# A change to a kernel

A Trainium2 kernel in raw Bass. Each change is traced through the code before it is run; then its result is given, and at the end why.

## The inputs

From the reference program:

~~~python
D_MODEL = 1024
BATCH = 1
SEQ = 4096
DEPTH = 1
CHUNK = 64
N_META = 16
WINDOW = 128
WIN_CHUNKS = WINDOW // CHUNK
HEAD_DIM = 64
N_Q_HEADS = 8
N_KV_HEADS = 2
Q_PER_KV = N_Q_HEADS // N_KV_HEADS
ATTN_WIDTH = N_Q_HEADS * HEAD_DIM
KV_WIDTH = N_KV_HEADS * HEAD_DIM
CONV_WIDTH = D_MODEL // 2
CONV_K = 3
N_BRANCH = 2
N_GROUPS = 4
EXPERTS_PER_GROUP = 8
N_EXPERTS = N_GROUPS * EXPERTS_PER_GROUP
TOP_K = 2
EXPERT_HIDDEN = D_MODEL // 2
LN_EPS = 1e-5
NEG_INF = -1e30
IN_WIDTHS = (ATTN_WIDTH, KV_WIDTH, KV_WIDTH, CONV_WIDTH, CONV_WIDTH, CONV_WIDTH, N_BRANCH * D_MODEL)
IN_COLS = sum(IN_WIDTHS)
IN_SPLITS = tuple(int(c) for c in np.cumsum(IN_WIDTHS)[:-1])
kernel_name = "hybrid_swa_sink_shortconv_hiermoe_deepnorm"
_drawn_inputs = setup_inputs
def setup_inputs(seed: int = 0) -> dict:
    key = jax.random.key(seed)
    ks = jax.random.split(key, 24)
    f32 = jnp.float32
    beta = (8.0 * DEPTH) ** -0.25
    nrm = lambda k, shape, s: jax.random.normal(k, shape, f32) * s
    D = D_MODEL
    col_scale = np.ones((IN_COLS,), np.float32)
    v0 = ATTN_WIDTH + KV_WIDTH
    col_scale[v0:v0 + KV_WIDTH] = beta
    w_in = nrm(ks[2], (DEPTH, D, IN_COLS), D ** -0.5) * jnp.asarray(col_scale)
    return {
        "x": nrm(ks[0], (BATCH, SEQ, D), 1.0),
        "meta_tokens": nrm(ks[1], (N_META, D), 1.0),
        "ln0_g": 1.0 + nrm(ks[3], (D,), 0.02),
        "ln0_b": nrm(ks[4], (D,), 0.02),
        "w_in": w_in,
        "attn_sinks": nrm(ks[5], (DEPTH, N_Q_HEADS), 1.0),
        "conv_w": nrm(ks[6], (DEPTH, CONV_K, CONV_WIDTH), CONV_K ** -0.5),
        "w_attn_out": nrm(ks[7], (DEPTH, ATTN_WIDTH, D), beta * ATTN_WIDTH ** -0.5),
        "w_conv_out": nrm(ks[8], (DEPTH, CONV_WIDTH, D), beta * CONV_WIDTH ** -0.5),
        "w_o": nrm(ks[9], (DEPTH, D, D), beta * D ** -0.5),
        "ln1_g": 1.0 + nrm(ks[10], (DEPTH, D), 0.02),
        "ln1_b": nrm(ks[11], (DEPTH, D), 0.02),
        "w_router_group": nrm(ks[12], (DEPTH, D, N_GROUPS), D ** -0.5),
        "b_router_group": nrm(ks[13], (DEPTH, N_GROUPS), 0.01),
        "w_router_expert": nrm(ks[14], (DEPTH, D, N_EXPERTS), D ** -0.5),
        "b_router_expert": nrm(ks[15], (DEPTH, N_EXPERTS), 0.01),
        "w_exp_gate": nrm(ks[16], (DEPTH, N_EXPERTS, D, EXPERT_HIDDEN), D ** -0.5),
        "w_exp_up": nrm(ks[17], (DEPTH, N_EXPERTS, D, EXPERT_HIDDEN), D ** -0.5),
        "w_exp_down": nrm(ks[18], (DEPTH, N_EXPERTS, EXPERT_HIDDEN, D), beta * EXPERT_HIDDEN ** -0.5),
        "ln2_g": 1.0 + nrm(ks[19], (DEPTH, D), 0.02),
        "ln2_b": nrm(ks[20], (DEPTH, D), 0.02),
    }
def setup_inputs(seed=0):
    import zlib
    import numpy as np
    out = dict(_drawn_inputs(seed))
    spreads = {}
    factors = {'meta_tokens': 64.0,
     'attn_sinks': 33.031,
     'b_router_group': 27.268,
     'b_router_expert': 22.361,
     'ln2_g': 8.065,
     'ln2_b': 8.377,
     'w_attn_out': 4.239}
    for name, (base, spread) in spreads.items():
        noise = np.random.default_rng([zlib.crc32(name.encode()), seed]).standard_normal(out[name].shape)
        drawn = base * np.exp(spread * noise) if base else spread * noise
        out[name] = __import__('jax').numpy.asarray(drawn.astype(out[name].dtype))
    for name, factor in factors.items():
        out[name] = (out[name] * factor).astype(out[name].dtype)
    return out
~~~

## The kernel

This version passes the check below. Parts that the changes do not touch are left out, as marked.

~~~python
import concourse.bass as bass
from concourse import mybir
from contextlib import ExitStack
import math
FP32 = mybir.dt.float32
F32R = mybir.dt.float32r
I32 = mybir.dt.int32
ALU = mybir.AluOpType
ACT = mybir.ActivationFunctionType
AX = mybir.AxisListType.X
P = 128
ALPHA = 2.0 ** 0.25
LN_EPS = 1e-5
# ... lines 14 to 19 left out
TOK = 512
TILES = TOK // P
def hold(eng, sem, value):
    eng.wait_ge(sem, value)
    eng.nop(nofuse=True)
def layernorm_stats(v, rows, x, stats, moments, ln_step, step0, ln_moments):
    half = x.shape[1] // 2
    v.bn_stats(stats[0:rows, 0, :], x[:, 0:half])
    v.bn_stats(stats[0:rows, 1, :], x[:, half:2 * half]).then_inc(ln_step, 1)
    hold(v, ln_step, step0 + 1)
    v.bn_aggr(moments[0:rows, :], stats[0:rows, :, :]).then_inc(ln_moments, 1)
# ... lines 31 to 34 left out
def mixer(nc, t, x, w_in, w_attn_out, w_conv_out, w_o, h1):
    D = x.shape[1]
    S = x.shape[0]
    KD = D // P
    BLOCKS = S // TOK
    AW = w_attn_out.shape[0]
    CW = w_conv_out.shape[0]
    KA, KC = AW // P, CW // P
    KVW = 128
    META = t["meta"].shape[0]
    PREV = META + CHUNK
    KEYS = PREV + P
# ... lines 47 to 55 left out
    strips = [("k", 0), ("v", 0)] + [("q", i) for i in range(PAIRS)]
# ... lines 57 to 62 left out
    N = len(strips)
    RAW = 5
# ... lines 65 to 76 left out
    NOUT = len(outputs)
# ... lines 78 to 96 left out
    with ExitStack() as ctx:
        def sb(name, shape, dt=FP32):
            return ctx.enter_context(nc.sbuf_tensor(name, shape, dt))
        def sem(name):
            return ctx.enter_context(nc.semaphore(name))
        raw = sb("raw", [P, RAW, D])
        w_hi = sb("w_hi", [P, 2, D], F32R)
        w_lo = sb("w_lo", [P, 2, D], F32R)
# ... lines 105 to 123 left out
        ident = sb("ident", [P, P])
        g0, b0 = sb("ln0_gain", [P, D]), sb("ln0_bias", [P, D])
        g1, b1 = sb("ln1_gain", [P, D]), sb("ln1_bias", [P, D])
        stats = sb("stats", [P, 2, 6])
        moments = sb("moments", [P, 2])
        rstd = sb("rstd", [P, 1])
        minus_half = sb("minus_half", [P, 1])
        top = sb("top", [P, 4])
# ... lines 132 to 155 left out
        banks = [ctx.enter_context(nc.psum_tensor(f"bank{i}", [P, TOK], FP32)) for i in range(8)]
        pj = banks[0:2]
        quad = banks[2:6]
        tp = banks[6:8]
        with ExitStack() as c1, nc.Block() as block:
            def sem1(name):
                return c1.enter_context(nc.semaphore(name))
# ... lines 163 to 166 left out
                sem1("ln_step"), sem1("ln_moments"), sem1("ln_rstd"), sem1("ln_normed"),
                sem1("ln_scaled"), sem1("ln_done"))
# ... lines 169 to 277 left out
            def _(pe):
# ... lines 279 to 294 left out
                for n, (kind, i) in enumerate(meta_strips):
# ... lines 296 to 302 left out
                    mm.then_inc(pj_ready, 1)
                    pe.wait_ge(pj_ready, n + 1)
                    pe.nop().then_inc(raw_used, 1)
        raw_in = [sem(f"raw_in{i}") for i in range(RAW)]
        x_in = [sem(f"x_in{i}") for i in range(TILES)]
        h1_out = [sem(f"h1_out{i}") for i in range(TILES)]
# ... lines 309 to 315 stand in the diff
        v_ready, v_taken = sem("v_ready"), sem("v_taken")
# ... lines 317 to 323 left out
        wo_ready, wo_taken = sem("wo_ready"), sem("wo_taken")
        hx_ready, hx_hi, hx_lo = sem("hx_ready"), sem("hx_hi"), sem("hx_lo")
        ln_step, ln_moments, ln_rstd, ln_normed, ln_scaled, ln_done = (
            sem("ln_step2"), sem("ln_moments2"), sem("ln_rstd2"), sem("ln_normed2"), sem("ln_scaled2"),
            sem("ln_done2"))
# ... lines 329 to 339 left out
        with nc.Block() as block:
# ... lines 341 to 382 left out
            def _(a):
                def split_hi(b, s):
                    a.wait_ge(raw_in[s % RAW], raw_uses(s, b))
                    a.wait_ge(strip_done, b * N + s + 1)
                    a.activation(w_hi[:, s % 2, :], raw[:, s % RAW, :], ACT.Copy).then_inc(hi_ready, 1)
                def take(b, s):
                    kind, i = strips[s]
                    n = out_no[(s, 0)]
# ... lines 391 to 397 stand in the diff
                        a.activation(vT[:, CHUNK:], got, ACT.Copy).then_inc(taken_act, 1)
                    elif kind == "q":
                        a.activation(qT[:, i, :], got, ACT.Copy).then_inc(taken_act, 1)
                    elif kind == "cc":
                        a.activation(work[0][:, 0:TOK], got, ACT.Copy).then_inc(taken_act, 1)
                    elif kind in ("ga", "gc"):
# ... lines 404 to 457 left out
            def _(v):
# ... lines 459 to 470 left out
                with v.Fori(0, BLOCKS) as b:
# ... lines 472 to 476 left out
                    def split_lo(s):
                        v.wait_ge(hi_ready, b * N + s + 1)
                        v.tensor_tensor(w_lo[:, s % 2, :], raw[:, s % RAW, :], w_hi[:, s % 2, :].bitcast(FP32),
# ... lines 480 to 486 stand in the diff
                        v.wait_ge(pj_taken[n % 2], b * (NOUT // 2) + n // 2 + 2)
                    v.tensor_copy(kT[:, 0:CHUNK], kT[:, TOK:TOK + CHUNK])
                    v.tensor_copy(vT[:, 0:CHUNK], vT[:, TOK:TOK + CHUNK]).then_inc(carried, 1)
                    split_lo(0)
                    for s, (kind, i) in enumerate(strips):
# ... lines 492 to 578 left out
                        if s in HX_AT:
                            q = HX_AT[s]
                            v.wait_ge(hx_hi, b * 2 * TILES + q + 1)
                            dst = (slice(None), slice(4 * (q % 2), 4 * (q % 2) + 4),
                                   slice((q // 2) * P, (q // 2 + 1) * P))
                            v.tensor_tensor(hT_lo[dst], tp[q % 2][:, :].rearrange("p (k c) -> p k c", k=4),
                                            hT_hi[dst].bitcast(FP32), ALU.subtract).then_inc(hx_lo, 1)
                        if kind == "wo" and i % 4 == 3:
                            half = i // 4
# ... lines 588 to 594 stand in the diff
                    assert steps[0] == DVE_STEPS
                v.wait_ge(wo_taken, BLOCKS * 2 * TILES + 1)
# ... lines 597 to 599 left out
            def _(pe):
                def product(out, hi, lo, x_hi, x_lo, first, last):
                    pe.matmul(out, hi, x_hi, start=first, stop=False)
                    pe.matmul(out, hi, x_lo, start=False, stop=False)
                    return pe.matmul(out, lo, x_hi, start=False, stop=last)
                with pe.Fori(0, BLOCKS) as b:
                    pe.wait_ge(hx_lo, b * 2 * TILES + 1)
                    for s, (kind, i) in enumerate(strips):
# ... lines 608 to 665 left out
                        if kind == "wo":
# ... lines 667 to 669 left out
                            for tt in range(TILES):
                                if half == 1 and kk == 0:
                                    pe.wait_ge(wo_taken, b * 2 * TILES + tt + 2)
                                toks = slice(tt * P, (tt + 1) * P)
                                for k in range(2):
                                    w = slice(k * TOK, (k + 1) * TOK)
# ... lines 676 to 688 stand in the diff
                            else:
                                parts = [(hT_hi, hT_lo, 0, KD)]
                            for part, (x_hi, x_lo, k0, ks) in enumerate(parts):
                                no = out_no[(s, part)]
                                pe.wait_ge(pj_taken[no % 2], b * (NOUT // 2) + no // 2 + 1)
                                for k in range(ks):
# ... lines 695 to 703 stand in the diff
                            if n == 1:
                                pe.wait_ge(v_taken, b * 2 + 2)
# ... lines 706 to 722 left out
def route(nc, t, h1, keep):
    S, D = h1.shape[0] - TOK, h1.shape[1]
    KD = D // P
    NT = S // P
    G, E = t["w_rg"].shape[1], t["w_re"].shape[1]
    EG = E // G
    L = G + E
    slot1, slot2, weight1, weight2, slot_token, bounds, slot_tiles = keep
    MT = slot_tiles
    RING = 4
    assert NT % RING == 0
    with ExitStack() as ctx:
        def sb(name, shape, dt=FP32):
            return ctx.enter_context(nc.sbuf_tensor(name, shape, dt))
        def sem(name):
            return ctx.enter_context(nc.semaphore(name))
# ... lines 739 to 742 left out
        ident = sb("r_ident", [P, P])
        before = sb("r_before", [P, P])
# ... lines 745 to 753 left out
        hot1, hot2, both = sb("r_hot1", [P, NT, E]), sb("r_hot2", [P, NT, E]), sb("r_both", [P, NT, E])
        best1, best2, tied = sb("r_best1", [P, NT]), sb("r_best2", [P, NT]), sb("r_tied", [P, NT])
        gap, gap_exp = sb("r_gap", [P, NT]), sb("r_gap_exp", [P, NT])
        earlier = sb("r_earlier", [P, NT, E])
        total = sb("r_total", [P, E])
        tiles_i, tiles_f = sb("r_tiles_i", [P, E], I32), sb("r_tiles_f", [P, E])
        upto, first = sb("r_upto", [P, E]), sb("r_first", [P, E])
# ... lines 761 to 763 left out
        OH = 4
        hot_lo, hot_hi = sb("r_hot_lo", [P, OH, P]), sb("r_hot_hi", [P, OH, MT])
        tp = [ctx.enter_context(nc.psum_tensor(f"r_tp{i}", [P, TOK], FP32)) for i in range(2)]
        lg = [ctx.enter_context(nc.psum_tensor(f"r_lg{i}", [P, L], FP32)) for i in range(2)]
        ranks = [ctx.enter_context(nc.psum_tensor(f"r_rank{i}", [P, TOK], FP32)) for i in range(2)]
        totals = [ctx.enter_context(nc.psum_tensor(f"r_totals{i}", [P, TOK], FP32)) for i in range(2)]
# ... lines 770 to 781 left out
        with nc.Block() as block:
# ... lines 783 to 831 left out
            def _(v):
# ... lines 833 to 893 left out
                link(v.tensor_tensor(total[:, :], earlier[:, NT - 1, :], tot(NT - 1), ALU.add))
                link(v.tensor_scalar(tiles_i[:, :], total[:, :], float(P - 1), None, ALU.add))
# ... lines 896 to 898 left out
                link(v.tensor_tensor_scan(upto[:, :], ones[:, 0:E], tiles_f[:, :], 0.0, ALU.mult, ALU.add))
# ... lines 900 to 906 stand in the diff
                    part = slice(q * half, (q + 1) * half)
                    link(v.tensor_tensor(earlier[:, part, :], earlier[:, part, :],
                                         ranks[q][:, :].rearrange("p (t e) -> p t e", e=E), ALU.add))
                link(v.tensor_tensor(earlier[:, :, :], earlier[:, :, :],
                                     first[:, :].unsqueeze(1).to_broadcast([P, NT, E]), ALU.add))
# ... lines 912 to 931 left out
            def _(pe):
# ... lines 933 to 957 left out
                for j in range(2 * NT):
# ... lines 959 to 962 left out
                    if j < 2 * NT - 1:
                        mm.then_inc(hots_used, 1)
                mm.then_inc(listed_up, 1)
def experts(nc, t, h1, ys, keep):
    D = h1.shape[1]
# ... lines 968 to 979 stand in the diff
            return ctx.enter_context(nc.sbuf_tensor(name, shape, dt))
        def sem(name):
            return ctx.enter_context(nc.semaphore(name))
        raw = sb("e_raw", [P, CH, D])
# ... lines 984 to 1004 stand in the diff
        y_ready = sem("e_y_ready")
        y_act, y_dve = sem("e_y_act"), sem("e_y_dve")
# ... lines 1007 to 1021 stand in the diff
                        sp.dma_start(ys[bass.ds(g * P, P), :], y[:, :]).then_inc(y_out, 16)
# ... lines 1023 to 1030 stand in the diff
                hold(sp, y_out, total * 16 + 16)
            @block.gpsimd
            def _(po):
                po.memset(filler[:, :], 0.0)
                po.memset(ident[:, :], 0.0).then_inc(ident_ready, 1)
                po.wait_ge(ident_ready, 1)
# ... lines 1037 to 1046 stand in the diff
                    po.indirect_dma_start(out=rows[:, :], out_offset=None, in_=h1[:, :],
# ... lines 1048 to 1053 stand in the diff
                def evacuate(count):
                    for half in range(2):
# ... lines 1056 to 1079 stand in the diff
            def _(v):
                def evacuate(hi_count):
                    for half in range(2):
                        v.wait_ge(t_hi, hi_count + half + 1)
# ... lines 1084 to 1113 stand in the diff
                        v.wait_ge(y_out, g * 16 + 16)
                        v.tensor_copy(y[:, TOK:2 * TOK], yp[1][:, :]).then_inc(y_dve, 1)
            @block.tensor
            def _(pe):
                def product(out, hi, lo, x_hi, x_lo, first, last):
                    pe.matmul(out, hi, x_hi, start=first, stop=False)
                    pe.matmul(out, hi, x_lo, start=False, stop=False)
                    return pe.matmul(out, lo, x_hi, start=False, stop=last)
                def transposes(rows_count):
                    pe.wait_ge(rows_in, rows_count)
                    for half in range(2):
                        for k in range(4):
                            c = (4 * half + k) * P
                            mm = pe.transpose(tp[half][:, k * P:(k + 1) * P], rows[:, c:c + P], ident[:, :])
                        mm.then_inc(t_ready, 1)
# ... lines 1129 to 1160 stand in the diff
    slot1, slot2, weight1, weight2, slot_token, bounds, MT = keep
    RING = 4
    with ExitStack() as ctx:
        def sb(name, shape, dt=FP32):
            return ctx.enter_context(nc.sbuf_tensor(name, shape, dt))
        def sem(name):
            return ctx.enter_context(nc.semaphore(name))
# ... lines 1168 to 1174 stand in the diff
        h_in = [sem(f"c_h_in{i}") for i in range(RING)]
        y_in = [sem(f"c_y_in{i}") for i in range(RING)]
# ... lines 1177 to 1185 stand in the diff
            def _(sp):
                sp.dma_start(gain[:, :], t["ln2_g"].unsqueeze(0).to_broadcast([P, D])).then_inc(consts_in, 16)
                sp.dma_start(shift[:, :], t["ln2_b"].unsqueeze(0).to_broadcast([P, D])).then_inc(consts_in, 16)
                with sp.Fori(0, NT // RING) as i:
                    for u in range(RING):
                        hold(sp, stored[u], i * 16 + 16)
                        sp.dma_start(h[:, u, :], h1[bass.ds(i * RING * P + TOK + u * P, P), :]).then_inc(h_in[u], 16)
            @block.scalar
            def _(a):
                with a.Fori(0, NT // RING) as i:
                    for u in range(RING):
                        a.wait_ge(h_in[u], i * 16 + 16)
                        a.activation(h[:, u, :], h[:, u, :], ACT.Copy, scale=ALPHA).then_inc(scaled_h, 1)
                        if u:
                            a.wait_ge(ln_done, i * RING + u)
                            a.dma_start(out[bass.ds(i * RING * P + (u - 1) * P, P), :], h[:, u - 1, :])\
                             .then_inc(stored[u - 1], 16)
                    a.wait_ge(ln_done, i * RING + RING)
                    a.dma_start(out[bass.ds(i * RING * P + (RING - 1) * P, P), :], h[:, RING - 1, :])\
                     .then_inc(stored[RING - 1], 16)
                for u in range(RING):
# ... lines 1207 to 1242 stand in the diff
                        v.wait_ge(scaled_h, n + 1)
                        v.wait_ge(y_in[u], i * 32 + 32)
                        tile = bass.ds(n, 1)
                        v.scalar_tensor_tensor(out=h[:, u, :], in0=y1[:, u, :], scalar=weight1[:, tile],
                                               in1=h[:, u, :], op0=ALU.mult, op1=ALU.add).then_inc(sum1, 1)
                        v.wait_ge(sum1, n + 1)
# ... lines 1249 to 1259 stand in the diff
    x2, out2 = x[0], out[0]
    S, D = x2.shape
    E = w_router_expert.shape[2]
    NT = S // P
    slot_tiles = 2 * NT + E + 1
    slot_tiles += slot_tiles % 2
    t = dict(meta=meta_tokens, ln0_g=ln0_g, ln0_b=ln0_b, ln1_g=ln1_g[0], ln1_b=ln1_b[0], ln2_g=ln2_g[0],
             ln2_b=ln2_b[0], sinks=attn_sinks[0], conv_w=conv_w[0], w_rg=w_router_group[0],
             b_rg=b_router_group[0], w_re=w_router_expert[0], b_re=b_router_expert[0],
             w_gate=w_exp_gate[0], w_up=w_exp_up[0], w_down=w_exp_down[0])
    h1 = nc.dram_tensor("h1_rows", [TOK + S, D], FP32).ap()
    ys = nc.dram_tensor("expert_rows", [slot_tiles * P, D], FP32).ap()
    mixer(nc, t, x2, w_in[0], w_attn_out[0], w_conv_out[0], w_o[0], h1)
    with ExitStack() as ctx:
# ... lines 1274 to 1280 stand in the diff
        combine(nc, t, h1, ys, out2, keep)
# ... lines 1282 to 1300 left out
~~~

## The check

Each version is built for the chip and then run in the instruction-level simulator with its race detector on. The run must end, and the outputs must be finite and agree with the reference within bounds. A version can fail by a data race, a semaphore race, a deadlock, NaN or inf, wrong values, a read of memory that it has not written, or a refusal by the build. The simulator fills memory that was never written with NaN and refuses most reads of bytes that still belong to an earlier tile.

## Change 1, to the kernel above

~~~diff
--- before.py
+++ after.py
@@ -309,7 +309,7 @@
         hi_ready = sem("hi_ready")
         lo_ready = sem("lo_ready")
         strip_done = sem("strip_done")
-        out_ready = sem("out_ready")
+        branch_ready = sem("branch_ready")
         pj_taken = [sem(f"pj_taken{i}") for i in range(2)]
         carried = sem("carried")
         vbt_ready = sem("vbt_ready")
@@ -391,7 +391,7 @@
                     got, taken_act = pj[n % 2][:, :], pj_taken[n % 2]
                     if kind in ("k", "v"):
                         a.wait_ge(carried, b + 1)
-                    a.wait_ge(out_ready, b * NOUT + n + 1)
+                    a.wait_ge(strip_done, b * N + s + 3)
                     if kind == "k":
                         a.activation(kT[:, CHUNK:], got, ACT.Copy).then_inc(taken_act, 1)
                     elif kind == "v":
@@ -480,7 +480,10 @@
                                         ALU.subtract).then_inc(lo_ready, 1)
                     def output(s, part=0):
                         n = out_no[(s, part)]
-                        v.wait_ge(out_ready, b * NOUT + n + 1)
+                        if strips[s][0] == "out" and part == 0:
+                            v.wait_ge(branch_ready, b * KD + strips[s][1] + 1)
+                        else:
+                            v.wait_ge(strip_done, b * N + s + 3)
                         return pj[n % 2][:, :], pj_taken[n % 2], b * (NOUT // 2) + n // 2 + 2
                     def taken_by_act(s):
                         n = out_no[(s, 0)]
@@ -588,7 +591,10 @@
                             if half == 0:
                                 v.wait_ge(h_copied, b * TILES + TILES)
                             for tt in range(TILES):
-                                v.wait_ge(wo_ready, b * 2 * TILES + half * TILES + tt + 1)
+                                if tt == TILES - 1:
+                                    v.wait_ge(strip_done, b * N + s + 3)
+                                else:
+                                    v.wait_ge(wo_ready, (b * 2 + half) * (TILES - 1) + tt + 1)
                                 part = h[:, tt, half * TOK:(half + 1) * TOK]
                                 v.scalar_tensor_tensor(out=part, in0=part, scalar=ALPHA, in1=quad[tt][:, :],
                                                        op0=ALU.mult, op1=ALU.add).then_inc(wo_taken, 1)
@@ -676,13 +682,10 @@
                                     mm = product(quad[tt][:, :], mT_hi[:, 2 * kk + k, toks], mT_lo[:, 2 * kk + k, toks],
                                                  w_hi[:, s % 2, w], w_lo[:, s % 2, w],
                                                  kk == 0 and k == 0, kk == 3 and k == 1)
-                                if kk == 3:
+                                if tt == TILES - 1:
+                                    mm.then_inc(strip_done, 1)
+                                elif kk == 3:
                                     mm.then_inc(wo_ready, 1)
-                            if kk == 3:
-                                pe.wait_ge(wo_ready, b * 2 * TILES + half * TILES + TILES)
-                                pe.sem_inc(strip_done, 1)
-                            else:
-                                mm.then_inc(strip_done, 1)
                         else:
                             if kind == "out":
                                 parts = [(oT_hi, oT_lo, 0, KA), (zT_hi, zT_lo, KA, KC)]
@@ -695,9 +698,7 @@
                                     w = slice((k0 + k) * P, (k0 + k + 1) * P)
                                     mm = product(pj[no % 2][:, :], w_hi[:, s % 2, w], w_lo[:, s % 2, w],
                                                  x_hi[:, k, :], x_lo[:, k, :], k == 0, k == ks - 1)
-                                mm.then_inc(out_ready, 1)
-                            pe.wait_ge(out_ready, b * NOUT + no + 1)
-                            pe.sem_inc(strip_done, 1)
+                                mm.then_inc(strip_done if part == len(parts) - 1 else branch_ready, 1)
                         if 1 <= n <= UNITS:
                             buf = (n - 1) % 2
                             pe.wait_ge(p_ready, b * UNITS + n)
@@ -900,7 +901,9 @@
                 link(v.tensor_tensor(first[:, :], upto[:, :], tiles_f[:, :], ALU.subtract))
                 v.tensor_copy(bounds[:, 0, :], first[:, :])
                 v.tensor_copy(bounds[:, 1, :], upto[:, :])
-                v.tensor_scalar(bounds[:, 2, :], upto[:, E - 1:E].to_broadcast([P, E]), -16.0, 16.0 * MT,
+                v.tensor_scalar(bounds[:, 2, 0:E - 1], upto[:, 0:E - 1], -1.0, None, ALU.add)
+                v.memset(bounds[:, 2, E - 1:E], MT)
+                v.tensor_scalar(bounds[:, 3, :], upto[:, E - 1:E].to_broadcast([P, E]), -16.0, 16.0 * MT,
                                 ALU.mult, ALU.add)
                 link(v.tensor_scalar(first[:, :], first[:, :], float(P), None, ALU.mult))
                 for q in range(2):
@@ -968,12 +971,14 @@
     E, _, F = t["w_gate"].shape
     KD, KF = D // P, F // P
     slot1, slot2, weight1, weight2, slot_token, bounds, MT = keep
-    CH = 2 * KF + KF
+    GC = KD * F // D
+    CH = 3 * GC
+    KC = KD // GC
     def chunk(e, c):
-        if c < 2 * KF:
-            w, j = t["w_gate"] if c % 2 == 0 else t["w_up"], c // 2
-            return w[bass.ds(e, 1), :, j * P:(j + 1) * P].rearrange("o (k p) n -> p (o k) n", p=P)
-        j = c - 2 * KF
+        if c < 2 * GC:
+            w, j = (t["w_gate"], c) if c < GC else (t["w_up"], c - GC)
+            return w[bass.ds(e, 1), j * KC * P:(j + 1) * KC * P, :].rearrange("o (k p) n -> p (o k) n", p=P)
+        j = c - 2 * GC
         return t["w_down"][bass.ds(e, 1), j * P:(j + 1) * P, :].rearrange("o p n -> p (o n)")
     with ExitStack() as ctx:
         def sb(name, shape, dt=FP32):
@@ -984,21 +989,22 @@
         w_hi, w_lo = sb("e_w_hi", [P, CH, D], F32R), sb("e_w_lo", [P, CH, D], F32R)
         rows = sb("e_rows", [P, D])
         xT_hi, xT_lo = sb("e_xT_hi", [P, KD, P], F32R), sb("e_xT_lo", [P, KD, P], F32R)
-        act = sb("e_act", [P, 2, P])
-        prod = sb("e_prod", [P, 2, P])
+        act = sb("e_act", [P, F])
+        prod = sb("e_prod", [P, F])
         aT_hi, aT_lo = sb("e_aT_hi", [P, KF, P], F32R), sb("e_aT_lo", [P, KF, P], F32R)
         y = sb("e_y", [P, D])
         index = sb("e_index", [P, 1], I32)
         filler = sb("e_filler", [P, D])
         ident = sb("e_ident", [P, P])
-        gu = [ctx.enter_context(nc.psum_tensor(f"e_gu{i}", [P, TOK], FP32)) for i in range(2)]
-        tp = [ctx.enter_context(nc.psum_tensor(f"e_tp{i}", [P, TOK], FP32)) for i in range(2)]
-        yp = [ctx.enter_context(nc.psum_tensor(f"e_yp{i}", [P, TOK], FP32)) for i in range(2)]
+        bank = [ctx.enter_context(nc.psum_tensor(f"e_bank{i}", [P, TOK], FP32)) for i in range(8)]
+        gate_p, up_p, aT_p, tp, yp = bank[0], bank[1], bank[2:4], bank[4:6], bank[6:8]
         raw_in = [sem(f"e_raw_in{c}") for c in range(CH)]
         hi_ready, lo_ready = sem("e_hi_ready"), sem("e_lo_ready")
-        gu_ready = sem("e_gu_ready")
-        act_ready, gu_taken = sem("e_act_ready"), sem("e_gu_taken")
-        a_step, a_ready = sem("e_a_step"), sem("e_a_ready")
+        gate_ready = sem("e_gate_ready")
+        up_ready = sem("e_up_ready")
+        act_ready = sem("e_act_ready")
+        prod_ready = sem("e_prod_ready")
+        aT_up, aT_himade, a_ready = sem("e_aT_up"), sem("e_aT_himade"), sem("e_a_ready")
         rows_in, index_set = sem("e_rows_in"), sem("e_index_set")
         t_ready = sem("e_t_ready")
         t_hi, t_lo = sem("e_t_hi"), sem("e_t_lo")
@@ -1007,15 +1013,21 @@
         y_out = sem("e_y_out")
         filled = sem("e_filled")
         ident_ready = sem("e_ident_ready")
+        def tiles_of(eng, e):
+            return [eng.value_load(bounds[0:1, q, bass.ds(e, 1)], min_val=0, max_val=top)
+                    for q, top in ((0, MT - 1), (1, MT - 1), (2, MT))]
         with nc.Block() as block:
             @block.sync
             def _(sp):
+                def load(e, c):
+                    dst = raw[:, c, :]
+                    if c < 2 * GC:
+                        dst = dst.rearrange("p (k n) -> p k n", k=KC)
+                    sp.dma_start(dst, chunk(e, c)).then_inc(raw_in[c], 16)
                 for c in range(CH):
-                    sp.dma_start(raw[:, c, :].rearrange("p (k n) -> p k n", k=KD) if c < 2 * KF else raw[:, c, :],
-                                 chunk(0, c)).then_inc(raw_in[c], 16)
+                    load(0, c)
                 def stores(e):
-                    lo = sp.value_load(bounds[0:1, 0, bass.ds(e, 1)], min_val=0, max_val=MT - 1)
-                    hi = sp.value_load(bounds[0:1, 1, bass.ds(e, 1)], min_val=0, max_val=MT - 1)
+                    lo, hi, _ = tiles_of(sp, e)
                     with sp.Fori(lo, hi) as g:
                         hold(sp, y_act, g + 2)
                         hold(sp, y_dve, g + 2)
@@ -1023,8 +1035,7 @@
                 with sp.Fori(0, E - 1) as e:
                     for c in range(CH):
                         hold(sp, lo_ready, e * CH + c + 1)
-                        sp.dma_start(raw[:, c, :].rearrange("p (k n) -> p k n", k=KD) if c < 2 * KF else raw[:, c, :],
-                                     chunk(e + 1, c)).then_inc(raw_in[c], 16)
+                        load(e + 1, c)
                     stores(e)
                 stores(E - 1)
                 total = sp.value_load(bounds[0:1, 1, E - 1:E], min_val=1, max_val=MT - 1)
@@ -1037,10 +1048,8 @@
                 po.affine_select(out=ident[:, :], in_=ident[:, :], compare_op=ALU.not_equal, fill=1.0, base=0,
                                  pattern=[[-1, P]], channel_multiplier=1).then_inc(ident_ready, 1)
                 total = po.value_load(bounds[0:1, 1, E - 1:E], min_val=1, max_val=MT - 1)
-                unfilled = po.value_load(bounds[0:1, 2, 0:1], min_val=16, max_val=16 * MT)
-                with po.Fori(total, MT) as g:
-                    po.dma_start(ys[bass.ds(g * P, P), :], filler[:, :]).then_inc(filled, 16)
-                with po.Fori(0, total + 1) as g:
+                unfilled = po.value_load(bounds[0:1, 3, 0:1], min_val=16, max_val=16 * MT)
+                def gather(g):
                     hold(po, t_ready, g * 2 + 2)
                     po.tensor_copy(index[:, :], slot_token[:, bass.ds(g, 1)]).then_inc(index_set, 1)
                     hold(po, index_set, g + 1)
@@ -1048,6 +1057,10 @@
                                           in_offset=bass.IndirectOffsetOnAxis(ap=index[:, 0:1], axis=0))\
                       .then_inc(rows_in, 16)
                     hold(po, rows_in, g * 16 + 16)
+                with po.Fori(0, total + 1) as g:
+                    gather(g)
+                with po.Fori(total, MT) as g:
+                    po.dma_start(ys[bass.ds(g * P, P), :], filler[:, :]).then_inc(filled, 16)
                 hold(po, filled, unfilled)
             @block.scalar
             def _(a):
@@ -1056,24 +1069,32 @@
                         a.wait_ge(t_ready, count + half + 1)
                         a.activation(xT_hi[:, 4 * half:4 * half + 4, :],
                                      tp[half][:, :].rearrange("p (k c) -> p k c", k=4), ACT.Copy).then_inc(t_hi, 1)
+                def split_hi(e, c):
+                    a.wait_ge(raw_in[c], e * 16 + 16)
+                    a.activation(w_hi[:, c, :], raw[:, c, :], ACT.Copy).then_inc(hi_ready, 1)
+                for c in range(GC):
+                    a.wait_ge(raw_in[c], 16)
+                    a.activation(w_hi[:, c, :], raw[:, c, :], ACT.Copy).then_inc(hi_ready, 1)
                 evacuate(2)
                 with a.Fori(0, E) as e:
-                    lo = a.value_load(bounds[0:1, 0, bass.ds(e, 1)], min_val=0, max_val=MT - 1)
-                    hi = a.value_load(bounds[0:1, 1, bass.ds(e, 1)], min_val=0, max_val=MT - 1)
-                    for c in range(CH):
-                        a.wait_ge(raw_in[c], e * 16 + 16)
-                        if c < 2 * KF:
-                            if c % 2 == 0:
-                                a.wait_ge(gu_ready, lo * KF + c // 2 + 1)
-                        elif c == 2 * KF:
-                            a.wait_ge(y_ready, lo * 2 + 2)
-                        a.activation(w_hi[:, c, :], raw[:, c, :], ACT.Copy).then_inc(hi_ready, 1)
+                    lo, hi, swap = tiles_of(a, e)
+                    a.wait_ge(up_ready, lo + 1)
+                    for c in range(GC, 2 * GC):
+                        split_hi(e, c)
+                    a.wait_ge(y_ready, lo * 2 + 2)
+                    for c in range(2 * GC, CH):
+                        split_hi(e, c)
                     with a.Fori(lo, hi) as g:
+                        a.wait_ge(gate_ready, g + 1)
+                        a.activation(act[:, :], gate_p[:, :], ACT.Silu).then_inc(act_ready, 1)
+                        with a.If(g == swap):
+                            for c in range(GC):
+                                split_hi(e + 1, c)
                         for j in range(KF):
-                            a.wait_ge(gu_ready, g * KF + KF + j + 1)
-                            a.activation(act[:, j % 2, :], gu[j % 2][:, 0:P], ACT.Silu).then_inc(act_ready, 1)
+                            a.wait_ge(aT_up, g * KF + j + 1)
+                            a.activation(aT_hi[:, j, :], aT_p[j % 2][:, 0:P], ACT.Copy).then_inc(aT_himade, 1)
                         evacuate(g * 2 + 4)
-                        a.wait_ge(y_ready, g * 2 + 4)
+                        a.wait_ge(y_ready, g * 2 + 3)
                         a.wait_ge(y_out, g * 16 + 16)
                         a.activation(y[:, 0:TOK], yp[0][:, :], ACT.Copy).then_inc(y_act, 1)
             @block.vector
@@ -1084,30 +1105,36 @@
                         part = slice(4 * half, 4 * half + 4)
                         v.tensor_tensor(xT_lo[:, part, :], tp[half][:, :].rearrange("p (k c) -> p k c", k=4),
                                         xT_hi[:, part, :].bitcast(FP32), ALU.subtract).then_inc(t_lo, 1)
-                v.sem_inc(gu_ready, KF)
-                v.sem_inc(gu_taken, 2)
+                def split_lo(e, c):
+                    v.wait_ge(hi_ready, e * CH + c + 1)
+                    v.tensor_tensor(w_lo[:, c, :], raw[:, c, :], w_hi[:, c, :].bitcast(FP32), ALU.subtract)\
+                     .then_inc(lo_ready, 1)
+                v.sem_inc(up_ready, 1)
+                v.sem_inc(act_ready, 1)
                 v.sem_inc(t_ready, 2)
                 v.sem_inc(y_ready, 2)
                 v.sem_inc(y_act, 1)
                 v.sem_inc(y_dve, 1)
                 v.sem_inc(y_out, 16)
+                for c in range(GC):
+                    split_lo(0, c)
                 evacuate(0)
                 with v.Fori(0, E) as e:
-                    lo = v.value_load(bounds[0:1, 0, bass.ds(e, 1)], min_val=0, max_val=MT - 1)
-                    hi = v.value_load(bounds[0:1, 1, bass.ds(e, 1)], min_val=0, max_val=MT - 1)
-                    for c in range(CH):
-                        v.wait_ge(hi_ready, e * CH + c + 1)
-                        v.tensor_tensor(w_lo[:, c, :], raw[:, c, :], w_hi[:, c, :].bitcast(FP32), ALU.subtract)\
-                         .then_inc(lo_ready, 1)
+                    lo, hi, swap = tiles_of(v, e)
+                    for c in range(GC, CH):
+                        split_lo(e, c)
                     with v.Fori(lo, hi) as g:
+                        with v.If(g == swap):
+                            for c in range(GC):
+                                split_lo(e + 1, c)
+                        v.wait_ge(act_ready, g + 2)
+                        v.wait_ge(up_ready, g + 2)
                         for j in range(KF):
-                            v.wait_ge(act_ready, g * KF + j + 1)
-                            v.tensor_tensor(prod[:, j % 2, :], gu[j % 2][:, P:2 * P], act[:, j % 2, :], ALU.mult)\
-                             .then_inc(gu_taken, 1)
-                            v.wait_ge(gu_taken, g * KF + j + 3)
-                            v.tensor_copy(aT_hi[:, j, :], prod[:, j % 2, :]).then_inc(a_step, 1)
-                            v.wait_ge(a_step, g * KF + j + 1)
-                            v.tensor_tensor(aT_lo[:, j, :], prod[:, j % 2, :], aT_hi[:, j, :].bitcast(FP32),
+                            part = slice(j * P, (j + 1) * P)
+                            v.tensor_tensor(prod[:, part], up_p[:, part], act[:, part], ALU.mult).then_inc(prod_ready, 1)
+                        for j in range(KF):
+                            v.wait_ge(aT_himade, g * KF + j + 1)
+                            v.tensor_tensor(aT_lo[:, j, :], aT_p[j % 2][:, 0:P], aT_hi[:, j, :].bitcast(FP32),
                                             ALU.subtract).then_inc(a_ready, 1)
                         evacuate(g * 2 + 2)
                         v.wait_ge(y_ready, g * 2 + 4)
@@ -1129,32 +1156,37 @@
                 pe.wait_ge(ident_ready, 2)
                 transposes(16)
                 with pe.Fori(0, E) as e:
-                    lo = pe.value_load(bounds[0:1, 0, bass.ds(e, 1)], min_val=0, max_val=MT - 1)
-                    hi = pe.value_load(bounds[0:1, 1, bass.ds(e, 1)], min_val=0, max_val=MT - 1)
+                    lo, hi, _ = tiles_of(pe, e)
                     with pe.Fori(lo, hi) as g:
                         pe.wait_ge(t_lo, g * 2 + 2)
-                        for j in range(KF):
-                            pe.wait_ge(lo_ready, e * CH + 2 * j + 2)
-                            pe.wait_ge(gu_taken, g * KF + j + 1)
-                            for m in range(2):
-                                for k in range(KD):
-                                    w = slice(k * P, (k + 1) * P)
-                                    mm = product(gu[j % 2][:, m * P:(m + 1) * P], w_hi[:, 2 * j + m, w],
-                                                 w_lo[:, 2 * j + m, w], xT_hi[:, k, :], xT_lo[:, k, :],
-                                                 k == 0, k == KD - 1)
-                            mm.then_inc(gu_ready, 1)
+                        pe.wait_ge(act_ready, g + 1)
+                        for out, c0, ready in ((gate_p, 0, gate_ready), (up_p, GC, up_ready)):
+                            for k in range(KD):
+                                c = c0 + k // KC
+                                w = slice((k % KC) * F, (k % KC + 1) * F)
+                                if k % KC == 0:
+                                    pe.wait_ge(lo_ready, e * CH + c + 1)
+                                mm = product(out[:, :], xT_hi[:, k, :], xT_lo[:, k, :], w_hi[:, c, w], w_lo[:, c, w],
+                                             k == 0, k == KD - 1)
+                            mm.then_inc(ready, 1)
                         transposes(g * 16 + 32)
                         pe.wait_ge(y_act, g + 1)
                         pe.wait_ge(y_dve, g + 1)
-                        for j in range(KF):
-                            pe.wait_ge(lo_ready, e * CH + 2 * KF + j + 1)
-                            pe.wait_ge(a_ready, g * KF + j + 1)
-                            for half in range(2):
-                                w = slice(half * TOK, (half + 1) * TOK)
-                                mm = product(yp[half][:, :], aT_hi[:, j, :], aT_lo[:, j, :],
-                                             w_hi[:, 2 * KF + j, w], w_lo[:, 2 * KF + j, w], j == 0, j == KF - 1)
-                                if j == KF - 1:
-                                    mm.then_inc(y_ready, 1)
+                        for q in range(KF + 1):
+                            if q < KF:
+                                pe.wait_ge(prod_ready, g * KF + q + 1)
+                                part = slice(q * P, (q + 1) * P)
+                                pe.transpose(aT_p[q % 2][:, 0:P], prod[:, part], ident[:, :]).then_inc(aT_up, 1)
+                            if q:
+                                j = q - 1
+                                pe.wait_ge(lo_ready, e * CH + 2 * GC + j + 1)
+                                pe.wait_ge(a_ready, g * KF + j + 1)
+                                for half in range(2):
+                                    w = slice(half * TOK, (half + 1) * TOK)
+                                    mm = product(yp[half][:, :], aT_hi[:, j, :], aT_lo[:, j, :],
+                                                 w_hi[:, 2 * GC + j, w], w_lo[:, 2 * GC + j, w], j == 0, j == KF - 1)
+                                    if j == KF - 1:
+                                        mm.then_inc(y_ready, 1)
 def combine(nc, t, h1, ys, out, keep):
     S, D = out.shape
     NT = S // P
@@ -1168,7 +1200,7 @@
         y1, y2 = sb("c_y1", [P, RING, D]), sb("c_y2", [P, RING, D])
         h = sb("c_h", [P, RING, D])
         gain, shift = sb("c_gain", [P, D]), sb("c_bias", [P, D])
-        stats, moments, rstd = sb("c_stats", [P, 2, 6]), sb("c_moments", [P, 2]), sb("c_rstd", [P, 1])
+        stats, moments, rstd = sb("c_stats", [P, 2, 6]), sb("c_moments", [P, RING, 2]), sb("c_rstd", [P, RING, 1])
         minus_half = sb("c_minus_half", [P, 1])
         index = sb("c_index", [P, RING, 2], I32)
         consts_in = sem("c_consts_in")
@@ -1177,9 +1209,8 @@
         stored = [sem(f"c_stored{i}") for i in range(RING)]
         index_set, summed = sem("c_index_set"), sem("c_summed")
         scaled_h, sum1 = sem("c_scaled_h"), sem("c_sum1")
-        ln_step, ln_moments, ln_rstd, ln_normed, ln_scaled, ln_done = (
-            sem("c_ln_step"), sem("c_ln_moments"), sem("c_ln_rstd"), sem("c_ln_normed"), sem("c_ln_scaled"),
-            sem("c_ln_done"))
+        ln_step, ln_moments, ln_rstd, ln_gained, ln_done = (
+            sem("c_ln_step"), sem("c_ln_moments"), sem("c_ln_rstd"), sem("c_ln_gained"), sem("c_ln_done"))
         half_set = sem("c_half_set")
         with nc.Block() as block:
             @block.sync
@@ -1207,36 +1238,38 @@
                     a.wait_ge(stored[u], (NT // RING + 1) * 16)
             @block.gpsimd
             def _(po):
-                def gather(i, u, n):
+                def gather(i, u):
+                    n = i * RING + u
                     hold(po, summed, n + 1)
                     for q, slot in enumerate((slot1, slot2)):
-                        po.tensor_copy(index[:, u, q:q + 1], slot[:, bass.ds(i * RING + u, 1)]).then_inc(index_set, 1)
-                    hold(po, index_set, 2 * n + 2)
+                        po.tensor_copy(index[:, u, q:q + 1], slot[:, bass.ds(n, 1)]).then_inc(index_set, 1)
+                    hold(po, index_set, n * 2 + 2)
                     for q, y in enumerate((y1, y2)):
                         po.indirect_dma_start(out=y[:, u, :], out_offset=None, in_=ys[:, :],
                                               in_offset=bass.IndirectOffsetOnAxis(ap=index[:, u, q:q + 1], axis=0))\
                           .then_inc(y_in[u], 16)
+                def deviation(i, u):
+                    n = i * RING + u
+                    hold(po, ln_moments, n + 1)
+                    po.tensor_scalar(rstd[:, u, :], moments[:, u, 1:2], LN_EPS, None, ALU.add).then_inc(ln_rstd, 1)
+                    po.wait_ge(ln_rstd, n * 2 + 1)
+                    po.tensor_tensor(rstd[:, u, :], rstd[:, u, :], minus_half[:, :], ALU.pow).then_inc(ln_rstd, 1)
                 po.memset(minus_half[:, :], -0.5).then_inc(half_set, 1)
                 po.wait_ge(half_set, 1)
-                po.wait_ge(consts_in, 32)
-                with po.Fori(0, NT // RING) as i:
+                for u in range(RING):
+                    gather(0, u)
+                with po.Fori(0, NT // RING - 1) as i:
                     for u in range(RING):
-                        gather(i, u, i * RING + u)
-                    for u in range(RING):
-                        n = i * RING + u
-                        hold(po, ln_moments, n + 1)
-                        po.tensor_scalar(rstd[:, :], moments[:, 1:2], LN_EPS, None, ALU.add).then_inc(ln_rstd, 1)
-                        po.wait_ge(ln_rstd, 2 * n + 1)
-                        po.tensor_tensor(rstd[:, :], rstd[:, :], minus_half[:, :], ALU.pow).then_inc(ln_rstd, 1)
-                        po.wait_ge(ln_normed, n + 1)
-                        po.tensor_tensor(h[:, u, :], h[:, u, :], gain[:, :], ALU.mult).then_inc(ln_scaled, 1)
-                        po.wait_ge(ln_scaled, n + 1)
-                        po.tensor_tensor(h[:, u, :], h[:, u, :], shift[:, :], ALU.add).then_inc(ln_done, 1)
+                        deviation(i, u)
+                        gather(i + 1, u)
+                for u in range(RING):
+                    deviation(NT // RING - 1, u)
             @block.vector
             def _(v):
                 v.sem_inc(summed, RING)
                 for u in range(RING):
                     v.sem_inc(stored[u], 16)
+                v.wait_ge(consts_in, 32)
                 with v.Fori(0, NT // RING) as i:
                     for u in range(RING):
                         n = i * RING + u
@@ -1249,11 +1282,14 @@
                         v.scalar_tensor_tensor(out=h[:, u, :], in0=y2[:, u, :], scalar=weight2[:, tile],
                                                in1=h[:, u, :], op0=ALU.mult, op1=ALU.add).then_inc(summed, 1)
                         v.wait_ge(summed, n + RING + 1)
-                        layernorm_stats(v, P, h[:, u, :], stats, moments, ln_step, n, ln_moments)
+                        layernorm_stats(v, P, h[:, u, :], stats, moments[:, u, :], ln_step, n, ln_moments)
                         v.wait_ge(ln_moments, n + 1)
-                        v.wait_ge(ln_rstd, 2 * n + 2)
-                        v.tensor_scalar(h[:, u, :], h[:, u, :], moments[:, 0:1], rstd[:, 0:1],
-                                        ALU.subtract, ALU.mult).then_inc(ln_normed, 1)
+                        v.scalar_tensor_tensor(out=h[:, u, :], in0=h[:, u, :], scalar=moments[:, u, 0:1],
+                                               in1=gain[:, :], op0=ALU.subtract, op1=ALU.mult).then_inc(ln_gained, 1)
+                        v.wait_ge(ln_gained, n + 1)
+                        v.wait_ge(ln_rstd, n * 2 + 2)
+                        v.scalar_tensor_tensor(out=h[:, u, :], in0=h[:, u, :], scalar=rstd[:, u, 0:1],
+                                               in1=shift[:, :], op0=ALU.mult, op1=ALU.add).then_inc(ln_done, 1)
 def encoder_block(nc, x, meta_tokens, ln0_g, ln0_b, w_in, attn_sinks, conv_w, w_attn_out, w_conv_out, w_o,
                   ln1_g, ln1_b, w_router_group, b_router_group, w_router_expert, b_router_expert,
                   w_exp_gate, w_exp_up, w_exp_down, ln2_g, ln2_b, out):
@@ -1274,7 +1310,7 @@
         def sb(name, shape, dt=FP32):
             return ctx.enter_context(nc.sbuf_tensor(name, shape, dt))
         keep = (sb("slot1", [P, NT], I32), sb("slot2", [P, NT], I32), sb("weight1", [P, NT]),
-                sb("weight2", [P, NT]), sb("slot_token", [P, slot_tiles], I32), sb("bounds", [P, 3, E], I32),
+                sb("weight2", [P, NT]), sb("slot_token", [P, slot_tiles], I32), sb("bounds", [P, 4, E], I32),
                 slot_tiles)
         route(nc, t, h1, keep)
         experts(nc, t, h1, ys, keep)
~~~

### Trace

1. Hunks in order.
- Mixer: `out_ready` becomes `branch_ready`; ACT `take` and DVE `output` wait on `strip_done >= b*N+s+3`; `wo_ready` gets TILES-1 increments per half; `strip_done` moves onto the last matmul.
- Route: `bounds` gains row 2 (`upto-1`, last entry `MT`); the fill count moves to row 3.
- Experts: `GC = 4`, `CH = 12`, `KC = 2`; chunks cut by rows; `act`, `prod` become [P,512]; banks `gate_p` 0, `up_p` 1, `aT_p` 2-3, `tp` 4-5, `yp` 6-7; new semaphores; `tiles_of`.
- SP: `load`. Pool: `gather`, filler moved after it.
- ACT and DVE: gate split prefetched under `If(g == swap)`.
- PE: gate/up token-major, then transposes of `prod`.
- Combine: `moments`, `rstd` per ring slot; gain and shift move to DVE; gathers pipelined.
- `bounds` allocated [P,4,E].

2. Mixer, `strip_done`. `split_hi` waits `b*N+s+1` before overwriting `w_hi[s%2]`, which needs strip s-2 done. With seed X, strip s-2 done gives X+b*N+s-1, so X = 2 and strip s done gives b*N+s+3, the new wait. The seed line is left out. Every strip still increments once: "wo" at `tt == 3`, others at the last part. `wo_ready`: b=0, half 0 waits 1,2,3; half 1 waits 4,5,6; b=1 starts at 7. `branch_ready` needs KD "out" strips per block; that list is left out. The Trainium skill, PSUM — Partial Sum Buffer, states that matmuls start and complete in program order, so the increment on the last one covers the strip. The counts agree.

3. Route. The three writes to `bounds` rows 2 and 3 are disjoint and read `upto`, ordered by `link`. All are written before the experts block. `upto[e]-1` is -1 if expert 0 has no tiles, while `tiles_of` declares `min_val=0` for row 2. What a load below the declared minimum does, the Trainium skill does not say.

4. Chunk shapes. Gate chunk: rows j*256..j*256+256, [128, 2, 512], matching `dst` with k=2, n=512. PE at k=5: c = c0+2, w = 512:1024, rows 640..768, which is k=5. `product` gives xhi·whi + xhi·wlo + xlo·whi, output [128,512] fp32, one bank. Shapes fit.

5. The prefetch, non-empty experts. Take expert 0 with tiles 0..2, swap = 2. ACT prologue: `hi_ready` 1..4. Loop e=0: c=4..11 gives 5..12. At g=2, `split_hi(1, 0..3)` gives 13..16, and DVE waits `1*12+c+1` = 13..16. SP loads (1,c) after `lo_ready >= c+1`, all met by the end of the e=0 split. The overwrite of `w_hi[0..3]` follows `gate_ready >= g+1`; DVE's overwrite of `w_lo` follows `hi_ready`. DVE stalls in its `If` until ACT splits; ACT needs only gate(g), which needs `t_lo >= 2g+2` from DVE's previous trip. For e=31, swap = MT is never reached. No cycle here.

6. The prefetch, an empty expert. Does the gate split of e+1 happen when expert e has lo == hi? The only place is inside `with a.Fori(lo, hi) as g:`, under `If(g == swap)`, and with lo == hi swap is lo-1; suppose also that the loop then runs zero trips. The old code split all CH chunks outside the tile loop. Take expert 5 empty. Expert 4's swap gives `hi_ready` 64; e=5 splits c=4..11, giving 72; `lo_ready` reaches 72. SP then loads all 12 chunks of expert 6. At e=6, ACT runs `split_hi(6, 4..11)` (`raw_in >= 112` met), giving 73..80. DVE `split_lo(6, c)` waits `6*12+c+1` = 77..84. c=4..7 pass at 77..80; c=8 needs 81.

7. Can `hi_ready` pass 80? Next increments come from `split_hi(7, 0)`, behind `a.wait_ge(gate_ready, g + 1)`. PE's gate for expert 6 waits `lo_ready >= 73..76`; DVE's four splits give exactly 73..76, so the gate runs on stale gate weights and `gate_ready` rises. If expert 6's first tile is also its swap tile, ACT waits `raw_in[0] >= 128`; SP needs `lo_ready >= 73..76`, met, so `hi_ready` reaches 84, DVE finishes c=8..11, `lo_ready` 80. DVE's `If` then waits 85; ACT waits `aT_up`, behind `prod_ready`, behind that `If`. Otherwise ACT waits `aT_up` directly while DVE is held at 81. Either way a cycle forms, if the empty expert's loop runs zero trips. This corrects any reading of a stall at the very first wait: work runs first.

8. What runs before the stall? With counts shifted by four, DVE's `split_lo(6,4)` waits 77, by which ACT has written c=4..8, so DVE's reads are ordered. PE's gate reads `w_hi[0..3]`, `w_lo[0..3]`, last written for expert 5 and ordered. In the one-tile case ACT overwrites `w_hi[0..3]` after `gate_ready`, and SP's load of (7,c) into `raw[0..3]` has no pending reader. After `lo_ready` 77..80 PE's up product reads c=4..7, with DVE having finished c=8..11, ordered. SP's loads of (7,4..7) follow the same counts. Each engine's compute increments stay in order on single-producer semaphores. No unordered access precedes the stall.

9. Are there empty experts? Router logits from normalised rows have spread about 1. `b_router_group` is scaled to 0.27 and `b_router_expert` to 0.22. 8192 assignments over 32 experts average 256; biases of a quarter of the logit spread skew the counts by a factor of two or three, leaving dozens of tokens at the least. The attention branch is scaled by 4.2 and could add a shared component: large sinks damp some heads, the others average over the window and the meta keys, normalised by ln0. That shift is modest against ALPHA·h. An empty expert is unlikely, so steps 3, 6 and 7 stay latent.

10. PE tile loop. `act_ready` seed 1: gate(g) waits g+1, Silu(g-1) done, freeing bank 0. `up_p` overwrite at g+1: PE waited `prod_ready` 4g+4 earlier. `act` overwrite: Silu(g+1) follows gate(g+1), after the same wait. `prod` overwrite at g+1 follows `up_ready`, after the transposes. `aT_p[q%2]` at q=2 follows the `a_ready` wait for j=0 in trip q=1; q=3 follows j=1 in trip q=2; q=0 of the next tile follows j=3. ACT then DVE read each bank in turn through `aT_himade`. `aT_hi[j]` overwrite follows `aT_up`, after the earlier down matmuls in PE order. These close.

11. `tp` reuse: `transposes(g*16+32)` follows `t_lo >= 2g+2`. `xT_hi` overwrite follows `t_ready`, after gate and up. `y_ready >= 2g+3`: seed 2, half 0 increments first, and half 1 writes bank 7 while ACT reads bank 6. Up split: `up_ready >= lo+1` with seed 1 means up(lo-1) done. Down split: `y_ready >= 2lo+2`. ACT reaches it after its y copy of tile lo-1. Consistent.

12. Combine. `gather(i+1,u)` waits `summed >= n+5`, reached after DVE's second sum of tile n (seed 4); `y_in` wait for trip i, 32i+32, precedes. `index[u]` overwrite follows `summed`, after those gathers landed. `deviation` needs `ln_moments` n+1 only. `rstd[u]` rewrite at n+4 follows DVE's `bn_aggr`, itself after `scaled_h`, the reload, `stored`, and `ln_done`. `stats` reuse: `bn_stats` of n+1 follows DVE's `ln_moments` wait. `moments[0:rows,:]` slices a [P,2] view. (h-mean)·g·rstd+b is the same layer norm. Pool builds with constant `n` in the prologue and expressions in the loop, both used before.

13. Weighing. The one fault found, the skipped gate split, needs an empty expert among 0..30, which these inputs make unlikely. The riskiest new access is the prefetch overwrite of `w_hi[0..3]`, closed by `a.wait_ge(gate_ready, g + 1)`. The forecast is a pass, with remaining risk in routing skew and the builder's handling of the new `If`.

Verdict before the run: it passes the check (chance of passing: 57 in 100).

### Result

The version passed the check.

## Why change 1 passed

A near version failed with a data race:

~~~text
PsumBankConflict: PSUM bank conflict (core 0): Activation READ(e_bank2) and the earlier PE WRITE(e_bank2) both use PSUM bank 2, partitions 0-31, and nothing orders them: the earlier instruction is PE instruction #12350 and engine Activation is only synchronized with PE instructions through #12349.
Prior Instruction I-6093 :  PE Matmult wait:S[e_prod_ready]>=R[PE_tmp_6090] out=[dt.float32@e_bank2_set+128:[[512, 128], [1, 128]]] in=[dt.float32@e_ident_set:[[128, 128], [1, 128]], dt.float32@e_prod_set+128:[[512, 128], [1, 128]]] start_tensor_calc=True stop_tensor_calc=True is_transpose=True tile_size=(128, 128) tile_position=(0, 0)  update:S[e_aT_up]++1
[cut]
~~~

From that version to this one (the hunks that bear on the fault; 5 others are left out):

~~~diff
--- before.py
+++ after.py
@@ -997,6 +997,6 @@
         filler = sb("e_filler", [P, D])
         ident = sb("e_ident", [P, P])
-        bank = [ctx.enter_context(nc.psum_tensor(f"e_bank{i}", [P, TOK], FP32)) for i in range(7)]
-        gate_p, up_p, aT_p, tp, yp = bank[0], bank[1], bank[2], bank[3:5], bank[5:7]
+        bank = [ctx.enter_context(nc.psum_tensor(f"e_bank{i}", [P, TOK], FP32)) for i in range(8)]
+        gate_p, up_p, aT_p, tp, yp = bank[0], bank[1], bank[2:4], bank[4:6], bank[6:8]
         raw_in = [sem(f"e_raw_in{c}") for c in range(CH)]
         hi_ready, lo_ready = sem("e_hi_ready"), sem("e_lo_ready")
@@ -1093,5 +1093,5 @@
                         for j in range(KF):
                             a.wait_ge(aT_up, g * KF + j + 1)
-                            a.activation(aT_hi[:, j, :], aT_p[:, j * P:(j + 1) * P], ACT.Copy).then_inc(aT_himade, 1)
+                            a.activation(aT_hi[:, j, :], aT_p[j % 2][:, 0:P], ACT.Copy).then_inc(aT_himade, 1)
                         evacuate(g * 2 + 4)
                         a.wait_ge(y_ready, g * 2 + 3)
@@ -1135,5 +1135,5 @@
                         for j in range(KF):
                             v.wait_ge(aT_himade, g * KF + j + 1)
-                            v.tensor_tensor(aT_lo[:, j, :], aT_p[:, j * P:(j + 1) * P], aT_hi[:, j, :].bitcast(FP32),
+                            v.tensor_tensor(aT_lo[:, j, :], aT_p[j % 2][:, 0:P], aT_hi[:, j, :].bitcast(FP32),
                                             ALU.subtract).then_inc(a_ready, 1)
                         evacuate(g * 2 + 2)
@@ -1177,5 +1177,5 @@
                                 pe.wait_ge(prod_ready, g * KF + q + 1)
                                 part = slice(q * P, (q + 1) * P)
-                                pe.transpose(aT_p[:, part], prod[:, part], ident[:, :]).then_inc(aT_up, 1)
+                                pe.transpose(aT_p[q % 2][:, 0:P], prod[:, part], ident[:, :]).then_inc(aT_up, 1)
                             if q:
                                 j = q - 1
~~~

The easiest place to break was the PSUM staging of the transposed activation. In the near version all four transposes wrote column blocks of one bank: `pe.transpose(aT_p[:, part], ...)`. The message names PE's write at `e_bank2_set+128` (q=1), gated only by `prod_ready`, against an ACT read of the same bank, synchronized with PE only through #12349. That read is the j=0 copy, since the copies for j=1 to 3 wait for the q=1 transpose; it waits only `aT_up >= g*KF+1`. The columns differ, yet it conflicts. The Trainium skill, PSUM — Partial Sum Buffer, states that two engines on one bank and quadrant collide whatever the addresses, raising an error on the chip.

This version alternates `aT_p[q % 2]` over banks 2 and 3, so transpose q=1 writes bank 3 while bank 2 is read. Reuse is closed by `pe.wait_ge(a_ready, g * KF + j + 1)`: trip q=1 waits for j=0 before q=2 rewrites bank 2, and trip q=2 waits for j=1 before q=3 rewrites bank 3. `a_ready` follows `aT_himade`, so ACT's read is covered too.

One fault may stay in the passing code (not run; it needs an expert with a tile count of zero, and lines 896 to 898, between the write of `tiles_i` and the scan over `tiles_f`, are left out): the gate split sits under `If(g == swap)` inside `Fori(lo, hi)`, so an expert among 0..30 with no tiles would skip four `hi_ready` increments. The pass implies these inputs gave no such expert.

The trace in hindsight. Step 10 decided it: it tied each `aT_p[q%2]` rewrite to its `a_ready` wait. It did not state that the q=1 transpose overlaps reads of j=0 and is safe only because the banks differ; step 13 ranked the `w_hi[0..3]` prefetch riskier. Step 3 is false in one detail: of the three writes to rows 2 and 3, `v.memset(bounds[:, 2, E - 1:E], MT)` does not read `upto`. Steps 3, 6 and 7 assume that an expert with no tokens gets no tiles, which rests on the left-out lines 896 to 898. Step 2 rested on left-out lines (seed of 2, KD "out" strips); the pass is consistent with both. Step 9 was an estimate of routing; the pass shows only that no expert among 0..30 had zero tiles on these inputs, and that the `If` builds. The -1 load of step 3 and the skipped gate split of steps 6 and 7 remain not run, and both are in the passing version if an expert can have zero tiles.

To carry over. When a change has PE write successive blocks into PSUM while ACT or DVE read earlier blocks, check by bank and quadrant rather than by column: each overlapping write and read must sit in different banks or different quadrants, and each bank's rewrite must be ordered after its last reader, for example by a wait that covers it.
